# A change to a kernel

A Trainium2 kernel in Tile. Each change is traced through the code before it is run; then its result is given, and at the end why.

## The inputs

From the reference program:

~~~python
D_MODEL = 1024
BATCH = 1
SEQ = 256
DEPTH = 2
N_EVEN = (DEPTH + 1) // 2
N_ODD = DEPTH // 2
A_HEADS = 8
A_HEAD_DIM = 64
A_WIDTH = A_HEADS * A_HEAD_DIM
MOBA_BLOCK = 256
MOBA_TOPK = 3
Q_CHUNK = 64
ROPE_THETA = 10000.0
B_HEADS = 8
B_HEAD_K = 32
B_HEAD_V = 64
B_KEY_WIDTH = B_HEADS * B_HEAD_K
B_VAL_WIDTH = B_HEADS * B_HEAD_V
GLA_GATE_RANK = 16
GLA_GATE_NORM = 16.0
GLA_CHUNK = 64
MIX_WIDTH = A_WIDTH + B_VAL_WIDTH
EVEN_PROJ = 3 * A_WIDTH + 2 * B_KEY_WIDTH + B_VAL_WIDTH + GLA_GATE_RANK + B_VAL_WIDTH
EVEN_SPLITS = (
    A_WIDTH,
    2 * A_WIDTH,
    3 * A_WIDTH,
    3 * A_WIDTH + B_KEY_WIDTH,
    3 * A_WIDTH + 2 * B_KEY_WIDTH,
    3 * A_WIDTH + 2 * B_KEY_WIDTH + B_VAL_WIDTH,
    3 * A_WIDTH + 2 * B_KEY_WIDTH + B_VAL_WIDTH + GLA_GATE_RANK,
)
D_RNN = D_MODEL
RG_BLOCKS = 4
RG_BLOCK_W = D_RNN // RG_BLOCKS
RG_CONV = 4
LRU_C = 8.0
D_FF = 3 * D_MODEL
FFN_CONV = 3
NORM_EPS = 1e-6
NEG_INF = -1e30
_first_inputs = first_inputs
CHUNK = 64
def setup_inputs(seed=0):
    out = dict(first_inputs(seed))
    for name, value in second_inputs(seed + 1).items():
        if name != "x":
            out[name + "_2"] = value
    return out
def setup_inputs(seed=0):
    import zlib
    import numpy as np
    out = dict(_drawn_inputs(seed))
    spreads = {}
    factors = {'ffn_norm_g': 4.688,
     'od_b_a': 200.0,
     'od_b_x': 200.0,
     'ffn1_pre_2': 3.134,
     'ffn1_post_2': 4.589,
     'b_gate_2': 35.186,
     'b_pool_group_2': 8.0,
     'pool_scale_2': 10.591,
     'ffn2_pre_2': 3.468,
     'ffn2_post_2': 5.11,
     'od_conv_b': 49.92,
     'od_w_a': 39.024,
     'od_w_x': 24.424,
     'od_lambda': 35.2,
     'mix_post_2': 2.769,
     'od_w_in': 8.0,
     'od_conv_w': 8.0,
     'od_w_out': 8.0}
    for name, (base, spread) in spreads.items():
        noise = np.random.default_rng([zlib.crc32(name.encode()), seed]).standard_normal(out[name].shape)
        drawn = base * np.exp(spread * noise) if base else spread * noise
        out[name] = __import__('jax').numpy.asarray(drawn.astype(out[name].dtype))
    for name, factor in factors.items():
        out[name] = (out[name] * factor).astype(out[name].dtype)
    return out
~~~

## The kernel

This version passes the check below. Parts that the changes do not touch are left out, as marked.

~~~python
import math
from contextlib import ExitStack
import numpy as np
import concourse.bass as bass
import concourse.tile as tile
from concourse import mybir
F32 = mybir.dt.float32
F32R = mybir.dt.float32r
I32 = mybir.dt.int32
AF = mybir.ActivationFunctionType
ALU = mybir.AluOpType
AX = mybir.AxisListType
P = 128
T = 256
D = 1024
DFF = 3072
DFF2 = 2816
EPS = 1e-6
WINDOWS = (2, 4, 8, 16)
LEVELS = (32, 16, 8, 4, 2, 1, 0)
LRU_C = 8.0
def _matrices(stages):
    seq = []
    def block(w, kt, j, c0=0):
        for k0 in range(0, kt, 8):
            seq.append((w, k0, min(8, kt - k0), c0 + 256 * j, 256))
    def tail(w, kt):
        for j in range(4):
            block(w, kt, j)
    for st in stages:
        if st == "even":
            seq.append(("ev_in", 0, 8, 0, 128))
            for j in range(12):
                block("ev_in", 8, j, 128)
            for k0 in (0, 4):
                for c in (0, 512):
                    seq.append(("ev_out", k0, 4, c, 512))
        elif st == "odd":
            for j in (4, 5, 6, 7):
                block("od_in", 8, j)
            seq.append(("od_ax", 0, 8, 0, 256))
            seq.append(("od_ax", 8, 8, 0, 256))
            for j in range(4):
                block("od_in", 8, j)
            tail("od_out", 8)
        elif st.startswith("cffn"):
            l = st[-1]
            for j in range(12):
                block("up" + l, 8, j)
                block("up" + l, 8, 12 + j)
            tail("down" + l, 24)
        elif st.startswith("ffn"):
            n, l = st[3], st[-1]
            for j in range(11):
                block(f"gu{n}{l}", 8, j)
                block(f"gu{n}{l}", 8, 11 + j)
            tail(f"dn{n}{l}", 22)
        elif st.startswith("mix"):
            l = st[-1]
            for j in range(4):
                for g in (1, 2, 0):
                    block("zin" + l, 8, 4 * g + j)
            for j in (3, 2, 1, 0):
                block("zin" + l, 8, 12 + j)
            for j in range(4):
                block("zin" + l, 8, 16 + j)
                block("zin" + l, 8, 20 + j)
                if j == 0:
                    block("pg" + l, 8, 0)
                else:
                    block("po" + l, 8, j - 1)
                block("co" + l, 8, j)
            block("po" + l, 8, 3)
            tail("wo" + l, 8)
    return seq
STAGES = ("even", "cffn0", "odd", "cffn1", "final",
          "ffn10", "mix0", "ffn20", "ffn11", "mix1", "ffn21")
def _ev_columns():
    gk = list(range(2560, 2576)) + [-1] * 112
    bq = list(range(1536, 1792))
    bk = list(range(1792, 2048))
    aq = list(range(0, 512))
    ak = list(range(512, 1024))
    av = list(range(1024, 1536))
    bv = list(range(2048, 2560))
    og = list(range(2576, 3088))
    return gk + bq + bk + bv + aq[:256] + ak[:256] + aq[256:] + ak[256:] + av + og
_VECS = [("mix_g0", 8), ("mix_g1", 8), ("ffn_g0", 8), ("ffn_g1", 8), ("final_g", 8),
         ("gk_b", 2), ("gla_g", 4), ("od_cw", 32), ("od_cb", 8), ("od_ba", 8), ("od_bx", 8),
         ("od_lam", 8), ("cw0", 144), ("cw1", 144), ("cb0", 48), ("cb1", 48)]
for _l in "01":
    _VECS += [("f1pre" + _l, 8), ("f1post" + _l, 8), ("mpre" + _l, 8), ("mpost" + _l, 8),
              ("f2pre" + _l, 8), ("f2post" + _l, 8), ("bgate" + _l, 16), ("cv" + _l, 24),
              ("bpg" + _l, 8), ("psc" + _l, 8)]
_VOFF = {}
_n = 0
for _k, _w in _VECS:
    _VOFF[_k] = (_n, _w)
    _n += _w
NV = _n
NV1 = _VOFF["gk_b"][0]
_CSTS = [("ident", 128), ("ones", 1), ("inv", 64), ("perm", 128), ("cos", 256), ("sin", 256),
         ("mask", 256), ("scan", 256), ("lev", 32 * len(LEVELS) + 32), ("bones", 2), ("bmask", 256)]
_COFF = {}
_n = 0
for _k, _w in _CSTS:
    _COFF[_k] = (_n, _w)
    _n += _w
NCST = _n
NC1 = _COFF["perm"][0]
def _constants():
    c = {}
    p = np.arange(P)
    t = np.arange(T)
    c["ident"] = np.eye(P)
    c["ones"] = np.ones((P, 1))
    c["inv"] = np.tile(np.concatenate([1.0 / np.minimum(np.arange(1, 17), w) for w in WINDOWS]), (P, 1))
    c["perm"] = (p[:, None] == (p[None, :] ^ 32)) * 1.0
    inv = (np.float32(10000.0) ** (-np.arange(32, dtype=np.float32) / np.float32(32))).astype(np.float32)
    ang = (t.astype(np.float32)[None, :] * inv[p % 32][:, None]).astype(np.float32)
    c["cos"] = np.cos(ang)
    c["sin"] = np.sin(ang) * np.where(p % 64 < 32, -1.0, 1.0)[:, None]
    c["mask"] = np.concatenate([np.zeros((P, P)), np.where(p[None, :] <= p[:, None], 0.0, -1e30)], 1)
    c["scan"] = np.tile((t % 64 != 0) * 1.0, (P, 1))
    s, q = p % 64, np.arange(64)
    lev = []
    for m in LEVELS:
        if m == 0:
            lev.append(s[:, None] == q[None, :])
        else:
            same = (s[:, None] // (2 * m)) == (q[None, :] // (2 * m))
            ok = same & (s[:, None] % (2 * m) < m) & (q[None, :] % (2 * m) >= m)
            lev.append(ok[:, q % (2 * m) >= m])
    c["lev"] = np.concatenate(lev, 1) * 1.0
    c["bones"] = (p[:, None] // 64 == np.arange(2)[None, :]) * 1.0
    c["bmask"] = (p[:, None] // 32 == np.arange(256)[None, :] // 64) * 1.0
    return np.concatenate([c[k].reshape(P, w) for k, w in _CSTS], 1).astype(np.float32)
def _pack(inp, stages):
    f = {k: np.ascontiguousarray(v) for k, v in inp.items()}
    ev = np.concatenate([f["ev_w_in"][0], np.zeros((D, 1), np.float32)], 1)
    mats = {"ev_in": ev[:, _ev_columns()], "ev_out": f["ev_w_out"][0], "od_in": f["od_w_in"][0],
            "od_ax": np.concatenate([f[k][0][g:g + 2].reshape(512, 256)
                                     for g in (0, 2) for k in ("od_w_a", "od_w_x")]),
            "od_out": f["od_w_out"][0]}
    for l in range(2):
        mats[f"up{l}"] = f["ffn_w_up"][l]
        mats[f"down{l}"] = f["ffn_w_down"][l]
        for n in "12":
            mats[f"gu{n}{l}"] = f[f"ffn{n}_w_gate_up_2"][l]
            mats[f"dn{n}{l}"] = f[f"ffn{n}_w_down_2"][l]
        mats[f"zin{l}"] = f["w_in_2"][l]
        mats[f"co{l}"] = f["w_conv_out_2"][l]
        mats[f"po{l}"] = f["w_pool_out_2"][l]
        mats[f"wo{l}"] = f["w_o_2"][l]
        mats[f"pg{l}"] = f["w_pool_group_2"][l].reshape(D, 256)
    parts = []
    for w, k0, kt, c0, nc in _matrices(stages):
        blk = mats[w][k0 * P:(k0 + kt) * P, c0:c0 + nc].reshape(kt, P, nc)
        parts.append(blk.transpose(1, 0, 2).reshape(-1))
    w = np.concatenate(parts)
    def vec(a):
        return a.reshape(-1, P).T
    def conv(a):
        return a.reshape(a.shape[0], -1, P).transpose(2, 1, 0).reshape(P, -1)
    v = {"final_g": vec(f["final_norm_g"]), "gk_b": vec(f["ev_b_gk2"][0]),
         "gla_g": vec(f["ev_gla_norm_g"][0]), "od_cw": conv(f["od_conv_w"][0]),
         "od_cb": vec(f["od_conv_b"][0]), "od_ba": vec(f["od_b_a"][0]), "od_bx": vec(f["od_b_x"][0]),
         "od_lam": vec(f["od_lambda"][0])}
    for l in range(2):
        v[f"mix_g{l}"] = vec(f["mix_norm_g"][l])
        v[f"ffn_g{l}"] = vec(f["ffn_norm_g"][l])
        v[f"cw{l}"] = conv(f["ffn_conv_w"][l])
        v[f"cb{l}"] = vec(f["ffn_conv_b"][l])
        v[f"f1pre{l}"] = vec(f["ffn1_pre_2"][l])
        v[f"f1post{l}"] = vec(f["ffn1_post_2"][l])
        v[f"mpre{l}"] = vec(f["mix_pre_2"][l])
        v[f"mpost{l}"] = vec(f["mix_post_2"][l])
        v[f"f2pre{l}"] = vec(f["ffn2_pre_2"][l])
        v[f"f2post{l}"] = vec(f["ffn2_post_2"][l])
        v[f"bgate{l}"] = vec(f["b_gate_2"][l])
        v[f"cv{l}"] = conv(f["conv_w_2"][l])
        v[f"bpg{l}"] = vec(f["b_pool_group_2"][l])
        v[f"psc{l}"] = vec(f["pool_scale_2"][l])
    vecs = np.concatenate([v[k] for k, _ in _VECS], 1)
    x = f["x"][0].T.reshape(8, P, T).transpose(1, 0, 2)
    return {"x": np.ascontiguousarray(x), "w": w, "vecs": np.ascontiguousarray(vecs),
            "gk2": f["ev_w_gk2"][0], "csts": _constants()}
HALVES = (slice(0, P), slice(P, T))
LAG = (2, 2)
WARM = (3, 8, 9)
class Norm:
    def __init__(self, k, count, done, fast):
        self.k, self.count, self.done, self.fast = k, count, done, fast
        self.st = None
        self.seen = 0
        self.acc = None
        self.rb = k.sp.tile([P, T], F32, tag="rb", name=k.name("rb"), bufs=4)
        self.r = k.sp.tile([P, 2], F32, tag="rr", name=k.name("rr"), bufs=4)
    def add(self, sq, n, to=8):
        k = self.k
        self.seen += n
        last = self.seen == 8
        if n == 2:
            if self.acc is None:
                self.acc = sq
            else:
                k.add(self.acc, self.acc, sq)
            if self.seen != to:
                return
            sq = self.acc
        k.task(self.rest(sq, n, last))
    def rest(self, sq, n, last):
        k = self.k
        yield
        first = self.st is None
        if first:
            self.st = k.bank([P, 512])
        for i in range(n):
            for hf, sl in enumerate(HALVES):
                k.matmul(self.st[:, hf:hf + 1], sq[:, i, sl], k.cst("ones"),
                         first and i == 0 and hf == 0, last and i == n - 1)
        if last:
            y = (k.rsqrt_act if self.fast else k.rsqrt)(self.st[:, 0:2], 2, self.count, self.r)
            if k.open:
                k.warm(WARM[1])
            yield
            b = self.st[:, T:2 * T]
            for hf, sl in enumerate(HALVES):
                k.matmul(b[:, sl], y[:, hf:hf + 1].to_broadcast([P, P]), k.ident, hf == 0, True)
            if k.open:
                k.warm(WARM[2])
            self.done(b)
class PreNorm:
    def __init__(self, k, gkey, fast):
        self.k, self.g = k, gkey
        self.norm = Norm(k, D, self.done, fast)
        self.h = k.rp.tile([P, 8, T], F32R, tag="xh", name=k.name("xh"))
        self.l = k.rp.tile([P, 8, T], F32R, tag="xl", name=k.name("xl"))
        self.src = [(self.h[:, i, :], self.l[:, i, :]) for i in range(8)]
        self.rb, self.r = self.norm.rb, self.norm.r
    def feed(self, t0, n, to=8):
        for t in range(t0, t0 + n):
            self.high(t)
        for t in range(t0, t0 + n):
            self.low(t)
        self.squares(t0, n, to)
    def high(self, t):
        k = self.k
        k.act(self.h[:, t, :], k.x[:, t, :], AF.Copy, scale=k.vec(self.g, t))
    def low(self, t):
        k = self.k
        k.stt(self.l[:, t, :], k.x[:, t, :], k.vec(self.g, t), self.h[:, t, :].bitcast(F32),
              ALU.mult, ALU.subtract)
    def squares(self, t0, n, to=8):
        k = self.k
        sq = k.u([P, n, T])
        k.act(sq, k.x[:, t0:t0 + n, :], AF.Square)
        self.norm.add(sq, n, to)
    def all_squares(self):
        k = self.k
        sq = []
        for t in range(0, 8, 2):
            yield
            sq.append(k.u())
            k.act(sq[-1], k.x[:, t:t + 2, :], AF.Square)
        yield
        for i in (1, 2, 3):
            k.add(sq[0], sq[0], sq[i])
        self.norm.seen = 8
        yield from self.norm.rest(sq[0], 2, True)
    ready = False
    def done(self, b):
        self.k.act(self.rb, b, AF.Copy)
        self.ready = True
class PostNorm:
    def __init__(self, k, gkey, half, nxt):
        self.k, self.nxt = k, nxt
        self.norm = Norm(k, D, self.done, True)
        self.hs = k.xp.tile([P, 8, T], F32, tag="hs", name=k.name("hs"))
        k.open += 1
        k.post = self.norm
        self.res = half is not None
        if half is not None and half != 1.0:
            self.g = k.small(8, "gh")
            k.ts(self.g, k.vec(gkey), half)
        else:
            self.g = k.vec(gkey)
        k.act(k.small(1, "dummy"), k.eps, AF.Sqrt)
    def evac(self, src, t0, n):
        k = self.k
        sq = k.u([P, n, T])
        k.act(sq, src, AF.Square)
        for i in range(n):
            k.act(self.hs[:, t0 + i, :], src[:, i, :], AF.Copy, scale=self.g[:, t0 + i:t0 + i + 1])
        self.norm.add(sq, n, 6)
    def feed(self, t0, n, to=6):
        self.evac(self.k.x[:, t0:t0 + n, :], t0, n)
    def done(self, b):
        k = self.k
        for t in range(9):
# ... lines 301 to 308 left out
            if t:
                self.nxt.low(t - 1)
        k.task(self.nxt.all_squares())
        k.open -= 1
class Residual:
    def __init__(self, k, nxt):
        self.k, self.nxt = k, nxt
    def evac(self, src, t0, n):
        k = self.k
        x = k.x[:, t0:t0 + n, :]
        k.add(x, src, x)
        self.nxt.feed(t0, n, 6)
class Output:
    def __init__(self, k, out):
        self.k, self.out = k, out
    def high(self, t):
        if t % 2:
            self.k.nc.sync.dma_start(self.out[:, t - 1:t + 1, :], self.k.x[:, t - 1:t + 1, :])
    def low(self, t):
        pass
    def feed(self, t0, n, to=8):
        for t in range(t0, t0 + n):
            self.high(t)
    def all_squares(self):
        yield
class Build:
    def __init__(self, ctx, tc, x, w, vecs, gk2, csts, out, stages):
        self.tc, self.nc = tc, tc.nc
        nc = tc.nc
        pool = lambda name, bufs=1, **kw: ctx.enter_context(tc.tile_pool(name=name, bufs=bufs, **kw))
        self.cp = pool("cp")
        self.wp = pool("wp", 3)
        self.rp = pool("rp")
        self.xp = pool("xp")
        self.up = pool("up", 13)
        self.sp = pool("sp", 4)
        self.ps = pool("ps", 8, space=bass.MemoryType.PSUM)
        self.n = 0
        self.w = w
        self.plan = _matrices(stages)
        self.offs = []
        o = 0
        for _, _, kt, _, ncol in self.plan:
            self.offs.append(o)
            o += P * kt * ncol
        self.raws, self.whs, self.wls = [], [], []
        self.nh = self.nl = 0
        self.taken = 0
        self.ahead = 2
        self.wq = None
        self.hold = False
        self.tasks = []
        self.sp8 = None
        self.open = 0
        with tc.manual_schedule():
            self.x = self.xp.tile([P, 8, T], F32, name="x")
            self.vt = self.cp.tile([P, NV], F32, name="vecs")
            self.c1 = self.cp.tile([P, NC1], F32, name="c1")
            nc.scalar.dma_start(self.vt[:, :NV1], vecs[:, :NV1])
            for j in range(4):
                nc.sync.dma_start(self.x[:, 2 * j:2 * j + 2, :], x[:, 2 * j:2 * j + 2, :])
                if j < 2:
                    self.load_half(0, j)
            for j in range(4):
                self.load_half(1 + j // 2, j % 2)
            nc.sync.dma_start(self.c1, csts[:, :NC1])
            nc.sync.dma_start(self.vt[:, NV1:], vecs[:, NV1:])
            self.gk2_d, self.csts_d = gk2, csts
            self.ident = self.cst("ident")
            self.eps = self.cp.tile([P, 1], F32, name="eps")
            nc.vector.memset(self.eps, EPS)
            self.act(self.small(1, "dummy"), self.eps, AF.Square)
            self.run(stages, out, ctx)
    def name(self, s):
        self.n += 1
        return f"{s}{self.n}"
    def u(self, shape=None):
        return self.up.tile(shape or [P, 2, T], F32, tag="u", name=self.name("u"))
    def small(self, n, tag="s"):
        return self.sp.tile([P, n], F32, tag=f"{tag}{n}", name=self.name(tag))
    def bank(self, shape=None):
        return self.ps.tile(shape or [P, 2, T], F32, tag="ps", name=self.name("ps"))
    def vec(self, key, i=None, n=1):
        o, w = _VOFF[key]
        if i is None:
            return self.vt[:, o:o + w]
        return self.vt[:, o + i:o + i + n]
    def cst(self, key):
        o, w = _COFF[key]
        if o < NC1:
            return self.c1[:, o:o + w]
        return self.c2[:, o - NC1:o - NC1 + w]
    def act(self, out, in_, func, **kw):
        self.nc.scalar.activation(out, in_, func, **kw)
    def tt(self, out, a, b, op):
        self.nc.vector.tensor_tensor(out, a, b, op=op)
    def mul(self, out, a, b):
        self.tt(out, a, b, ALU.mult)
    def add(self, out, a, b):
        self.tt(out, a, b, ALU.add)
    def stt(self, out, a, s, b, op0, op1):
        self.nc.vector.scalar_tensor_tensor(out, a, s, b, op0=op0, op1=op1)
    def ts(self, out, a, s1, s2=None, op0=ALU.mult, op1=ALU.add):
        if s2 is None:
            self.nc.vector.tensor_scalar(out, a, s1, None, op0=op0)
        else:
            self.nc.vector.tensor_scalar(out, a, s1, s2, op0=op0, op1=op1)
    def matmul(self, out, lhsT, rhs, start, stop):
        self.nc.tensor.matmul(out, lhsT, rhs, start=start, stop=stop, skip_group_check=True)
    def b2(self, rb):
        return rb[:, None, :].to_broadcast([P, 2, T])
    def task(self, g):
        self.tasks.append(g)
        self.step(g)
    def step(self, g):
        try:
            next(g)
        except StopIteration:
            self.tasks.remove(g)
    def slot(self):
        self.sl = getattr(self, 'sl', 0) + 1
        self.prepare()
        for g in list(self.tasks):
            self.step(g)
    def drain(self):
        while self.tasks:
            for g in list(self.tasks):
                self.step(g)
    def gated(self, g):
        nm = self.nm
        while not nm.ready:
            yield
        yield from g
    def settle(self):
        if self.open:
            st = self.post.st
            self.warm(WARM[0], st[:, T:2 * T])
        while self.open:
            for g in list(self.tasks):
                self.step(g)
        self.hold = False
    def warm(self, n, ps=None):
        wh = self.whs[self.taken] if self.taken < len(self.whs) else self.nm.h.rearrange("p k t -> p (k t)")
        if ps is None:
            ps = self.bank([P, T])
            start = True
        else:
            start = False
        for i in range(n):
            self.matmul(ps, wh[:, 0:P], wh[:, 0:T], start and i == 0, i == n - 1)
    def until(self, cond):
        while not cond():
            self.slot()
    def load(self, upto):
        while len(self.raws) < min(len(self.plan), upto):
            i = len(self.raws)
            _, _, kt, _, ncol = self.plan[i]
            n = kt * ncol
            raw = self.wp.tile([P, 2048], F32, tag="raw", name=self.name("raw"))
            src = self.w[self.offs[i]:self.offs[i] + P * n].rearrange("(p f) -> p f", p=P)
            self.nc.sync.dma_start(raw[:, :n], src)
            self.raws.append(raw)
    def load_half(self, i, h):
        _, _, kt, _, ncol = self.plan[i]
        n = kt * ncol
        if h == 0:
            self.raws.append(self.wp.tile([P, 2048], F32, tag="raw", name=self.name("raw")))
        src = self.w[self.offs[i]:self.offs[i] + P * n].rearrange("(p f) -> p f", p=P)
        c = slice(n // 2 * h, n // 2 * h + n // 2)
        self.nc.sync.dma_start(self.raws[i][:, c], src[:, c])
    def piece(self, q):
        i = q // 2
        _, _, kt, _, ncol = self.plan[i]
        n = kt * ncol // 2
        return i, slice(n * (q % 2), n * (q % 2) + n)
    def high(self):
        i, c = self.piece(self.nh)
        self.load(i + 3)
        if self.nh % 2 == 0:
            pool = self.wq if self.wq is not None and i % 4 == 3 else self.wp
            self.whs.append(pool.tile([P, 2048], F32R, tag="wh", name=self.name("wh")))
            self.wls.append(pool.tile([P, 2048], F32R, tag="wl", name=self.name("wl")))
        self.nc.scalar.copy(self.whs[i][:, c], self.raws[i][:, c])
        self.nh += 1
    def low(self):
        i, c = self.piece(self.nl)
        self.tt(self.wls[i][:, c], self.raws[i][:, c], self.whs[i][:, c].bitcast(F32), ALU.subtract)
        self.nl += 1
        if self.nl % 2 == 0:
            self.raws[i] = None
    def prepare(self):
        for _ in range(2):
            if self.nl < self.nh:
                self.low()
            goal = 2 * min(len(self.plan), self.taken + self.ahead)
            if not self.hold and self.nh < goal:
                self.high()
            if self.nh >= goal - 2:
                break
    def chunk(self, key, k0=0, c0=None):
        i = self.taken
        while self.nl < 2 * (i + 1):
            if self.nh < 2 * (i + 1):
                self.high()
# ... lines 513 to 520 left out
    def three(self, ps, wh, wl, xh, xl, start, stop):
        self.matmul(ps, wh, xh, start, False)
        self.matmul(ps, wh, xl, False, False)
        self.matmul(ps, wl, xh, False, stop)
    def block(self, key, src, j, evac, c0=0):
        kt = len(src)
        ps = self.bank()
        for k0 in range(0, kt, 8):
            wh, wl = self.chunk(key, k0, c0 + 256 * j)
            for m in range(2):
                c = slice(P * m, P * m + P)
                for k in range(min(8, kt - k0)):
                    xh, xl = src[k0 + k]
                    self.three(ps[:, m, :], wh[:, k, c], wl[:, k, c], xh, xl,
                               k0 + k == 0 and m == 0, k0 + k == kt - 1)
                self.slot()
        self.task(self.gated(evac(j, ps)))
    def first(self, src, blocks):
        self.ahead -= 1
# ... lines 540 to 555 left out
        for (_, j, evac), ps in zip(blocks, pss):
            self.task(self.gated(evac(j, ps)))
    def tail(self, key, src, evac):
        kt = 8 if callable(src) else len(src)
        def ev(j, ps):
            evac(ps, 2 * j, 2)
            return
            yield
# ... lines 564 to 569 left out
        src = [get(k) for k in range(kt)]
        self.block(key, src, 2, ev)
        pss = [self.bank([P, 1, T]) for _ in range(2)]
        for k0 in range(0, kt, 8):
            wh, wl = self.chunk(key, k0, 768)
            end = k0 + 8 >= kt
            if end and self.open:
                while self.nl < 2 * min(len(self.plan), self.taken + self.ahead):
                    self.prepare()
                self.hold = True
# ... lines 580 to 587 left out
    def pairs(self, wh, wl, row, src, g):
        ps = self.bank()
        for m in range(2):
            c = slice(P * m, P * m + P)
            for k in range(2):
                xh, xl = src[2 * g + k]
                self.three(ps[:, m, :], wh[:, row + k, c], wl[:, row + k, c], xh, xl,
                           m == 0 and k == 0, k == 1)
        return ps
    def parts(self, y, out, key):
        h = self.fp.tile([P, 2, T], F32R, tag="f", name=self.name("f"))
        l = self.fp.tile([P, 2, T], F32R, tag="f", name=self.name("f"))
        self.act(h, y, AF.Copy)
        yield
        self.tt(l, y, h.bitcast(F32), ALU.subtract)
        for i in range(2):
            out[2 * key + i] = (h[:, i, :], l[:, i, :])
    def operands(self, d):
        def get(k):
            self.until(lambda: k in d)
            return d[k]
        return get
# ... lines 610 to 638 left out
    def run(self, stages, out, ctx):
# ... lines 640 to 646 left out
        def sink(i):
            if i == len(stages):
                return Output(self, out), None
            if stages[i] == "final":
                nxt, nm = sink(i + 1)
                return PostNorm(self, "final_g", None, nxt), nm
            prev = stages[i - 1] if i else ""
            nm = PreNorm(self, names[stages[i]], prev.startswith(("final", "ffn", "mix")))
            return nm, nm
# ... lines 656 to 666 left out
        sq = nm.all_squares()
        self.task(sq)
        self.step(sq)
        self.step(sq)
# ... lines 671 to 680 left out
    def later(self, ctx):
        self.fp = ctx.enter_context(self.tc.tile_pool(name="fp", bufs=24))
        self.wq = ctx.enter_context(self.tc.tile_pool(name="wq", bufs=1))
        self.ahead = 3
    def residual(self, mk):
        nxt, self.nm2 = mk()
        return Residual(self, nxt).evac
    def postnorm(self, gkey, half, mk):
        nxt, self.nm2 = mk()
        return PostNorm(self, gkey, half, nxt).evac
    def scaled(self, nm, ps):
        z = self.u()
        self.mul(z, ps, self.b2(nm.rb))
        return z
    def conv_first(self, z, y, wkey, taps, j, bias=None):
        for i in range(2):
            n = 2 * j + i
            w = self.vec(wkey, n * taps + taps - 1)
            if bias:
                self.act(y[:, i, :], z[:, i, :], AF.Identity, scale=w, bias=self.vec(bias, n))
            else:
                self.act(y[:, i, :], z[:, i, :], AF.Copy, scale=w)
    def conv_rest(self, z, y, wkey, taps, j):
        for d in range(1, taps):
            for i in range(2):
                n = 2 * j + i
                self.stt(y[:, i, d:], z[:, i, :T - d], self.vec(wkey, n * taps + taps - 1 - d),
                         y[:, i, d:], ALU.mult, ALU.add)
    def cffn(self, st, nm, mk):
# ... lines 710 to 712 left out
        def evac(j, ps):
# ... lines 714 to 723 left out
            yield
            while j - 12 not in us:
                yield
            self.mul(y, y, us.pop(j - 12))
# ... lines 728 to 734 left out
    def lazy(self, d, n):
        get = self.operands(d)
        class L:
            def __len__(s):
                return n
            def __getitem__(s, k):
                return get(k)
        return L()
    def ffn(self, st, nm, mk):
# ... lines 744 to 746 left out
        def evac(j, ps):
            if j < 11:
# ... lines 749 to 754 left out
                return
            while j - 11 not in gs:
                yield
            y = self.u()
# ... lines 759 to 767 left out
    def mixer(self, st, nm, mk):
        l = st[-1]
        ya, d, pool, mix = {}, {}, {}, {}
        src = nm.src
        zin = "zin" + l
        keep = {}
        def evac_c(j, ps):
            if "rb2" not in keep:
                keep["rb2"] = self.sp.tile([P, T], F32, tag="rb", name=self.name("rb"), bufs=4)
                self.mul(keep["rb2"], nm.rb, nm.rb)
            c = self.u()
            self.mul(c, ps, self.b2(keep["rb2"]))
            keep["c", j - 4] = c
            return
            yield
        def evac_v(j, ps):
            z = keep.pop(("c", j - 8))
            self.mul(z, ps, z)
            y = self.u()
            self.conv_first(z, y, "cv" + l, 3, j - 8)
            yield
            self.conv_rest(z, y, "cv" + l, 3, j - 8)
            self.mul(y, y, self.b2(nm.rb))
            keep["y", j - 8] = y
        def evac_b(j, ps):
            while ("y", j) not in keep:
                yield
            y = keep.pop(("y", j))
            self.mul(y, ps, y)
            yield
            yield from self.parts(y, ya, j)
        self.first(src, [(zin, 4, evac_c), (zin, 8, evac_v)])
        self.block(zin, src, 0, evac_b)
        for j in range(1, 4):
            self.block(zin, src, 4 + j, evac_c)
            self.block(zin, src, 8 + j, evac_v)
            self.block(zin, src, j, evac_b)
        def evac_p(jj, ps):
# ... lines 806 to 808 left out
            s, sh = p, 1
            while sh < win:
                yield
                s2 = self.u()
# ... lines 813 to 825 left out
        def gate(base, off):
            def f(j, ps):
                z = self.scaled(nm, ps)
                yield
                for i in range(2):
                    self.act(z[:, i, :], z[:, i, :], AF.Sigmoid,
                             bias=self.vec("bgate" + l, off + 2 * (j - base) + i))
                keep[off, j - base] = z
            return f
        def evac_pg(g, ps):
            y = self.u()
            for m in range(2):
                self.ts(y[:, m, :], ps[:, m, :], self.vec("bpg" + l, 2 * g + m),
                        self.vec("psc" + l, 2 * g + m), ALU.add, ALU.mult)
            yield
            yield from self.parts(y, pool, g)
        def evac_co(j, ps):
            while (0, j) not in keep:
                yield
            z = keep.pop((0, j))
            self.mul(z, ps, z)
            keep["co", j] = z
        def evac_po(j, ps):
            while (8, j) not in keep or ("co", j) not in keep:
                yield
            z = keep.pop((8, j))
            self.mul(z, ps, z)
            self.add(z, z, keep.pop(("co", j)))
            yield
            yield from self.parts(z, mix, j)
        for j in range(4):
            self.block(zin, src, 16 + j, gate(16, 0))
            self.block(zin, src, 20 + j, gate(20, 8))
            if j == 0:
                ws = self.chunk("pg" + l)
                for g in (3, 2, 1, 0):
                    self.until(lambda: 2 * g + 1 in d)
                    ps = self.pairs(*ws, 2 * g, d, g)
                    if g % 2 == 0:
                        self.slot()
                    self.task(evac_pg(g, ps))
            else:
                self.block("po" + l, self.lazy(pool, 8), j - 1, evac_po)
# ... lines 869 to 871 left out
    def softplus8(self):
        lam = self.vec("od_lam")
        s8 = lambda: self.small(8, "o")
        c8 = lambda n: self.cp.tile([P, 8], F32, name=n)
# ... lines 876 to 909 left out
    def odd(self, st, nm, mk):
        if self.sp8 is None:
            self.task(self.softplus8())
            self.drain()
        sp8, nsp8 = self.sp8
        xc, xcf, ys, gs, hs = {}, {}, {}, {}, {}
        src = nm.src
        aa = self.xp.tile([P, 8, T], F32, tag="hs", name="od_a")
        def evac_x(j, ps):
            j -= 4
            z = self.scaled(nm, ps)
            y = self.u()
            self.conv_first(z, y, "od_cw", 4, j, "od_cb")
            yield
            self.conv_rest(z, y, "od_cw", 4, j)
            xcf[j] = y
            yield
            yield from self.parts(y, xc, j)
        rs, ivs = {}, {}
        def evac_g(j, ps):
            z = self.scaled(nm, ps)
            yield
            while "sqrt" not in rs:
                yield
            self.act(z, z, AF.Gelu_apprx_tanh)
            yield
            while j not in hs:
                yield
            self.mul(z, z, hs[j])
            yield
            yield from self.parts(z, ys, j)
        def gate(g, pa, px):
            r, iv = self.u(), self.u()
            for m in range(2):
                self.act(r[:, m, :], pa[:, m, :], AF.Sigmoid, bias=self.vec("od_ba", 2 * g + m))
                self.act(iv[:, m, :], px[:, m, :], AF.Sigmoid, bias=self.vec("od_bx", 2 * g + m))
            yield
            self.mul(iv, iv, xcf[g])
            rs[g], ivs[g] = r, iv
        def recur(g0):
            while g0 + 1 not in rs:
                yield
            pair = (g0, g0 + 1)
# ... lines 953 to 977 left out
        def gates(g0):
            wh, wl = self.chunk("od_ax", 4 * g0)
            for g in (g0, g0 + 1):
                self.until(lambda: 2 * g + 1 in xc)
                o = 2 * (g - g0)
                pa = self.pairs(wh, wl, o, xc, g)
                px = self.pairs(wh, wl, 4 + o, xc, g)
                self.slot()
                self.task(gate(g, pa, px))
            self.task(recur(g0))
        self.first(src, [("od_in", 4, evac_x), ("od_in", 5, evac_x)])
        self.block("od_in", src, 6, evac_x)
# ... lines 990 to 995 left out
    def even(self, st, nm, mk):
        nc = self.nc
        with ExitStack() as ctx:
            mp = ctx.enter_context(self.tc.tile_pool(name="mp", bufs=1))
            self.fp = ctx.enter_context(self.tc.tile_pool(name="ep", bufs=8))
            c2 = mp.tile([P, NCST - NC1], F32, name="c2")
            self.c2 = c2
            gk2 = mp.tile([16, 256], F32, name="gk2")
            nc.sync.dma_start(gk2, self.gk2_d)
            self.load(3)
            nc.sync.dma_start(c2, self.csts_d[:, NC1:])
            self.even_body(nm, mk, mp, gk2)
    def even_body(self, nm, mk, mp, gk2):
        nc = self.nc
        rb, src = nm.rb, nm.src
        mt = lambda name, shape=None: mp.tile(shape or [P, 2, T], F32, name=name)
        sh = lambda tag, bufs, name: mp.tile([P, 2, T], F32, tag=tag, bufs=bufs, name=name)
        E = self.E = {}
        cat = {}
        ps = self.bank([P, T])
        wh, wl = self.chunk("ev_in")
        for k in range(8):
            self.three(ps, wh[:, k, :], wl[:, k, :], src[k][0], src[k][1], k == 0, k == 7)
        self.slot()
        self.slot()
        b = mt("b")
        bq, bk = mt("bq"), mt("bk")
        def decay():
            zg = mt("zg", [16, T])
            while not nm.ready:
                yield
            self.mul(zg, ps[0:16, :], rb[0:16, :])
            yield
            pg = self.bank()
            for i in range(2):
                self.matmul(pg[:, i, :], gk2[:, P * i:P * i + P], zg, i == 0, True)
            lz, la = self.u(), self.u()
            for i in range(2):
                self.act(lz[:, i, :], pg[:, i, :], AF.Identity, bias=self.vec("gk_b", i))
            self.act(la, lz, AF.Abs)
            self.act(la, la, AF.Exp, scale=-1.0)
            self.act(la, la, AF.Ln, bias=1.0)
            yield
            self.stt(la, lz, 0.0, la, ALU.min, ALU.subtract)
            for i in range(2):
                nc.vector.tensor_tensor_scan(b[:, i, :], self.cst("scan"), la[:, i, :], 0.0,
                                             op0=ALU.mult, op1=ALU.add)
            E["b"] = True; print('b', self.sl, self.taken)
        def evac_bq(j, ps):
            self.stt(bq, ps, float(32 ** -0.5), self.b2(rb), ALU.mult, ALU.mult)
            return
            yield
        def evac_bk(j, ps):
            self.mul(bk, ps, self.b2(rb))
            E["bk"] = True; print('bk', self.sl, self.taken)
            return
            yield
        self.task(decay())
        self.block("ev_in", src, 0, evac_bq, P)
        self.block("ev_in", src, 1, evac_bk, P)
        cr, sr = self.cst("cos"), self.cst("sin")
        def rope():
            while not nm.ready:
                yield
            self.mul(cr, cr, rb)
            self.mul(sr, sr, rb)
        self.task(rope())
        qk = {}
        A = mt("A", [P, 4, 4, 64])
        nc.gpsimd.memset(A, 0.0)
        self.task(self.gla_scores(bq, bk, b, A))
        def evac_rope(j, ps):
            z = self.u()
            self.act(z, ps, AF.Copy)
            yield
            pz = self.bank()
            self.matmul(pz, self.cst("perm"), z, True, True)
            q = sh("qk", 4, f"qk{j}")
            self.mul(q, z, self.b2(cr))
            yield
            t = self.u()
            self.mul(t, pz, self.b2(sr))
            self.add(q, q, t)
            qk[j - 4] = q
            if j % 2:
                self.task(self.attention(qk[j - 5], q, (j - 5) // 2))
        pT = mp.tile([P, 8, 3, P], F32, tag="big", name="pT")
        E["pT"] = pT
        va, vb = {}, {}
        def evac_v(dst, tag, j):
            def f(ps):
                t = sh(tag, 2, f"{tag}{j}")
                for hf in range(2):
                    self.act(t[:, hf, :], ps[:, hf, :], AF.Copy, scale=nm.r[:, hf:hf + 1])
                dst[j] = t
                return
                yield
            return f
        for j in range(2):
            self.block_tok("ev_in", src, evac_v(vb, "vb", j))
        og = {}
        self.task(self.gla_states(bq, bk, b, vb, mp))
        self.task(self.gla_out(bq, b, vb, A, og, mp, cat))
        for j in range(4, 8):
            self.block("ev_in", src, j, evac_rope, P)
        for j in range(2):
            self.block_tok("ev_in", src, evac_v(va, "va", j))
        for j in range(2):
            self.task(self.attention_values(va, j, cat))
        def evac_og(j, ps):
            j -= 10
            z = self.u()
            self.mul(z, ps, self.b2(rb))
            yield
            self.act(z, z, AF.Silu)
            og[j] = z
        self.task(self.softplus8())
        self.block("ev_in", src, 10, evac_og, P)
        self.block("ev_in", src, 11, evac_og, P)
        evac = self.residual(mk)
        pss = [self.bank() for _ in range(4)]
        for k0 in (0, 4):
            for c in range(2):
                wh, wl = self.chunk("ev_out", k0, 512 * c)
                for m in range(4):
                    j = 2 * c + m // 2
                    cc = slice(P * m, P * m + P)
                    for k in range(4):
                        self.until(lambda: k0 + k in cat)
                        xh, xl = cat[k0 + k]
                        self.three(pss[j][:, m % 2, :], wh[:, k, cc], wl[:, k, cc], xh, xl,
                                   k0 + k == 0 and m % 2 == 0, k0 + k == 7)
                    if m % 2:
                        self.slot()
                        if k0:
                            if j < 3:
                                evac(pss[j], 2 * j, 2)
                            else:
                                for i in range(2):
                                    evac(pss[j][:, i:i + 1, :], 6 + i, 1)
    def block_tok(self, key, src, evac):
        ps = self.bank()
        wh, wl = self.chunk(key)
        for hf, s in enumerate(HALVES):
            for k in range(8):
                xh, xl = src[k]
                self.matmul(ps[:, hf, :], xh[:, s], wh[:, k, :], hf == 0 and k == 0, False)
                self.matmul(ps[:, hf, :], xl[:, s], wh[:, k, :], False, False)
                self.matmul(ps[:, hf, :], xh[:, s], wl[:, k, :], False, k == 7)
            self.slot()
        self.task(evac(ps))
    def attention(self, q, k, lo):
        for qt in (1, 0):
            for par in range(2):
                self.task(self.attention_group(q, k, lo, qt, par))
                yield
    def attention_group(self, q, k, lo, qt, par):
        nc = self.nc
        nk = P * (qt + 1)
        rows = slice(64 * par, 64 * par + 64)
        ps = self.bank([P, 2, nk])
        for i in range(2):
            self.matmul(ps[:, i, :], q[rows, i, P * qt:P * qt + P], k[rows, i, 0:nk], i == 0, True)
        yield
        s = self.u([P, 2, nk])
        mk = self.cst("mask")[:, T - nk:][:, None, :].to_broadcast([P, 2, nk])
        self.stt(s, ps, 0.125, mk, ALU.mult, ALU.add)
        mx, nmx = self.small(2, "mx"), self.small(2, "nmx")
        nc.vector.tensor_reduce(mx, s, axis=AX.X, op=ALU.max)
        self.ts(nmx, mx, -1.0)
        yield
        sm = self.small(2, "sm")
        for i in range(2):
            self.act(s[:, i, :], s[:, i, :], AF.Exp, bias=nmx[:, i:i + 1], accum_out=sm[:, i:i + 1])
        yield
        rc = self.small(2, "rc")
        nc.vector.reciprocal(rc, sm)
        self.mul(s, s, rc[:, :, None].to_broadcast([P, 2, nk]))
        yield
        pt = self.bank([P, 2, qt + 1, P])
        for i in range(2):
            for kt in range(qt + 1):
                nc.tensor.transpose(pt[:, i, kt, :], s[:, i, P * kt:P * kt + P], self.ident)
        yield
        pT = self.E["pT"]
        h0 = 4 * lo + par
        self.act(pT[:, h0:h0 + 3:2, qt:2 * qt + 1, :], pt, AF.Copy)
        self.E["soft"] = self.E.get("soft", 0) + 1; print('soft', self.sl, self.taken)
    def attention_values(self, va, j, cat):
        pT = self.E["pT"]
        while self.E.get("soft", 0) < 4 + 4 * j or j not in va:
            yield
        yield
        ps = self.bank()
        first = [True, True]
        for i in range(2):
            for hh in range(2):
# ... lines 1193 to 1198 left out
                first[hh] = False
        print('av', j, self.sl, self.taken)
        y = self.u()
        self.act(y, ps, AF.Copy)
        yield
        yield from self.parts(y, cat, j)
    def gla_scores(self, bq, bk, b, A):
        nc = self.nc
        E = self.E
        while "b" not in E or "bk" not in E:
            yield
        def operands(m):
            e = self.u()
            v = lambda t: t.rearrange("p i (n h m) -> p (i n) h m", h=2, m=m)
            ev, bv, qv, kv = v(e), v(b), v(bq), v(bk)
            ref = bv[:, :, 0, m - 1:m].to_broadcast([P, T // m, m])
            self.tt(ev[:, :, 0, :], ref, bv[:, :, 0, :], ALU.subtract)
            self.tt(ev[:, :, 1, :], bv[:, :, 1, :], ref, ALU.subtract)
            yield
            self.act(e, e, AF.Exp, scale=1.0 / 16.0)
            yield
            self.mul(ev[:, :, 0, :], ev[:, :, 0, :], kv[:, :, 0, :])
            self.mul(ev[:, :, 1, :], ev[:, :, 1, :], qv[:, :, 1, :])
            return e
        def levels(group):
            ops = []
            for m in group:
                if m:
                    e = yield from operands(m)
                    ops.append((e, e))
                else:
                    ops.append((bk, bq))
            yield
            nq = 64 if group == (0,) else 32
            pss = [self.bank([P, len(group), 4, nq]) for _ in range(4)]
            for x, (m, (kk, qq)) in enumerate(zip(group, ops)):
                for cc in range(2):
                    for ti in range(2):
                        for par in range(2):
                            c = slice(64 * (2 * cc + par), 64 * (2 * cc + par) + 64)
                            for r in range(4):
                                rows = slice(32 * r, 32 * r + 32)
                                q = qq[rows, ti, c]
                                if m:
                                    q = q.rearrange("p (n h m) -> p n h m", h=2, m=m)[:, :, 1, :]
                                self.matmul(pss[r][64 * par:64 * par + 64, x, 2 * cc + ti, :],
                                            kk[rows, ti, c], q, x == 0 and cc == 0 and ti == 0, True)
                yield
            for x, m in enumerate(group):
                li = LEVELS.index(m)
                lev = self.cst("lev")[:, 32 * li:32 * li + nq].bitcast(I32)
                for r in range(4):
                    if m:
                        o = A[:, r, :, :].rearrange("p g (n h m) -> p g n h m", h=2, m=m)[:, :, :, 1, :]
                        nc.vector.copy_predicated(
                            o, lev.rearrange("p (n m) -> p n m", m=m)[:, None].to_broadcast([P, 4, 32 // m, m]),
                            pss[r][:, x].rearrange("p g (n m) -> p g n m", m=m))
                    else:
                        nc.vector.copy_predicated(A[:, r, :, :], lev[:, None, :].to_broadcast([P, 4, 64]),
                                                  pss[r][:, x])
                E["levels"] = E.get("levels", 0) + 1; print('LV', m, self.sl, self.taken)
        for group in ((32, 16), (8, 4), (2, 1), (0,)):
            self.task(levels(group))
            for _ in range(LAG[0]):
                yield
    def gla_states(self, bq, bk, b, vb, mp):
        nc = self.nc
        E = self.E
        while "b" not in E:
            yield
        mt = lambda name, shape=None: mp.tile(shape or [P, 2, T], F32, name=name)
        ch = lambda t: t.rearrange("p i (c s) -> p (i c) s", s=64)
        ks = self.u()
        last = ch(b)[:, :, 63:64].to_broadcast([P, 8, 64])
        self.tt(ch(ks), last, ch(b), ALU.subtract)
        yield
        qs = mt("qs")
        dl = mt("dl", [P, 2, 4])
        self.act(ks, ks, AF.Exp, scale=1.0 / 16.0)
        self.act(qs, b, AF.Exp, scale=1.0 / 16.0)
        yield
        self.mul(ks, ks, bk)
        nc.vector.tensor_copy(dl, qs.rearrange("p i (c s) -> p i c s", s=64)[:, :, :, 63])
        self.mul(qs, qs, bq)
        yield
        while 1 not in vb:
            yield
        sts = self.xp.tile([P, 8, T], F32, tag="hs", name="gla_s")
        pk = self.bank([P, 2, 2, P])
        for i in range(2):
            for hf in range(2):
                nc.tensor.transpose(pk[:, i, hf, :], ks[:, i, P * hf:P * hf + P], self.ident)
        yield
        kT = sts[:, 0:2, :].rearrange("p i (h t) -> p i h t", h=2)
        self.act(kT, pk, AF.Copy)
        yield
        S = []
        for c in range(3):
            Sp = sts[:, 2 * c + 2:2 * c + 4, :]
            par, hf = c % 2, c // 2
            rows = slice(64 * par, 64 * par + 64)
            pn = self.bank()
            for i in range(2):
                self.matmul(pn[:, i, :], kT[rows, i, hf, :], vb[i][rows, hf, :], i == 0, True)
            yield
            bm = self.b2(self.cst("bmask"))
            if c == 0:
                self.mul(Sp, pn, bm)
            else:
                tmp = self.u()
                self.mul(tmp, pn, bm)
                for i in range(2):
                    self.stt(Sp[:, i, :], S[-1][:, i, :], dl[:, i, c:c + 1], tmp[:, i, :], ALU.mult, ALU.add)
            S.append(Sp)
        E["S"], E["qs"] = S, qs; print('S', self.sl, self.taken)
    def gla_out(self, bq, b, vb, A, og, mp, cat):
        nc = self.nc
        E = self.E
        while "S" not in E or E.get("levels", 0) < len(LEVELS):
            yield
        S, qs = E["S"], E["qs"]
        yield
        print('gla_out', self.sl, self.taken)
        po = [self.bank([P, 4, 2, 64]) for _ in range(2)]
        for par in range(2):
            first = True
            for cc in (1, 0):
                c = 2 * cc + par
                rows = slice(64 * par, 64 * par + 64)
                cs = slice(64 * c, 64 * c + 64)
                for f in range(4):
                    i = f // 2
                    o = po[par][:, f, cc, :]
                    if c:
                        self.matmul(o, S[c - 1][:, i, P * (f % 2):P * (f % 2) + P], qs[:, i, cs], first, False)
                        first = False
                    for hh in range(2):
                        h = 2 * f + hh
                        self.matmul(o[64 * hh:64 * hh + 64, :],
                                    vb[i][rows, cc, 64 * (h % 4):64 * (h % 4) + 64],
                                    A[rows, h % 4, 2 * cc + i, :], False, True)
        yield
        o = [self.u() for _ in range(2)]
        for j in range(2):
            ov = o[j].rearrange("p f (c a s) -> p f c a s", a=2, s=64)
            for par in range(2):
                self.act(ov[:, :, :, par, :], po[par][:, 2 * j:2 * j + 2], AF.Copy)
        sq = [self.u() for _ in range(2)]
        for j in range(2):
            self.act(sq[j], o[j], AF.Square)
        for _ in range(LAG[1]):
            yield
        st = self.bank([P, 2, 4, 2])
        for hf in range(2):
            for f in range(4):
                self.matmul(st[:, hf, f, :], sq[f // 2][:, f % 2, P * hf:P * hf + P], self.cst("bones"),
                            hf == 0 and f == 0, True)
        r = self.small(16, "r")
        self.rsqrt(st.rearrange("p a b c -> p (a b c)"), 16, 64, r)
        rw = []
        for j in range(2):
            rw.append(self.u())
            for hf in range(2):
                nc.vector.tensor_copy(
                    rw[j][:, hf].rearrange("p (a v) -> p a v", v=64),
                    r[:, 8 * hf + 4 * j:8 * hf + 4 * j + 4, None].to_broadcast([P, 4, 64]))
        for _ in range(LAG[1]):
            yield
        ys = []
        for j in range(2):
            pb = self.bank()
            for i in range(2):
                for hf in range(2):
                    self.matmul(pb[:, i, P * hf:P * hf + P],
                                rw[j][:, hf, P * i:P * i + P], self.ident,
                                i == 0 and hf == 0, True)
            y = self.u()
            for i in range(2):
# ... lines 1377 to 1380 left out
        for j in range(2):
            while j not in og:
                yield
            self.mul(ys[j], ys[j], og[j]); print('og', self.sl, self.taken)
            yield from self.parts(ys[j], cat, 2 + j)
def build(tc, x, w, vecs, gk2, csts, out, stages=STAGES):
    with ExitStack() as ctx:
        Build(ctx, tc, x, w, vecs, gk2, csts, out, stages)
def kernel(**inputs):
# ... lines 1390 to 1395 left out
    for k, a in arrays.items():
        a = np.ascontiguousarray(a)
        feed[f"in_{k}_dram"] = a
        args.append(nc.dram_tensor(f"in_{k}_dram", a.shape, mybir.dt.from_np(a.dtype), kind="ExternalInput").ap())
    args.append(nc.dram_tensor("out_0_dram", (P, 8, T), F32, kind="ExternalOutput").ap())
# ... lines 1401 to 1406 left out
~~~

## The check

Each version is built for the chip and then run in the instruction-level simulator with its race detector on. The run must end, and the outputs must be finite and agree with the reference within bounds. A version can fail by a data race, a semaphore race, a deadlock, NaN or inf, wrong values, a read of memory that it has not written, or a refusal by the build. The simulator fills memory that was never written with NaN and refuses most reads of bytes that still belong to an earlier tile. Tile gives a tile its slot at its first write; tiles of one tag take their slots in the order in which the code first writes them, while other ready work may be reordered; a deadlock over slots is found when the kernel is built.

## Change 1, to the kernel above

~~~diff
--- before.py
+++ after.py
@@ -84,7 +84,7 @@
     av = list(range(1024, 1536))
     bv = list(range(2048, 2560))
     og = list(range(2576, 3088))
-    return gk + bq + bk + bv + aq[:256] + ak[:256] + aq[256:] + ak[256:] + av + og
+    return gk + bq + bk + aq[:256] + ak[:256] + aq[256:] + ak[256:] + bv + av + og
 _VECS = [("mix_g0", 8), ("mix_g1", 8), ("ffn_g0", 8), ("ffn_g1", 8), ("final_g", 8),
          ("gk_b", 2), ("gla_g", 4), ("od_cw", 32), ("od_cb", 8), ("od_ba", 8), ("od_bx", 8),
          ("od_lam", 8), ("cw0", 144), ("cw1", 144), ("cb0", 48), ("cb1", 48)]
@@ -1076,9 +1076,9 @@
             t = self.u()
             self.mul(t, pz, self.b2(sr))
             self.add(q, q, t)
-            qk[j - 4] = q
+            qk[j - 2] = q
             if j % 2:
-                self.task(self.attention(qk[j - 5], q, (j - 5) // 2))
+                self.task(self.attention(qk[j - 3], q, (j - 3) // 2))
         pT = mp.tile([P, 8, 3, P], F32, tag="big", name="pT")
         E["pT"] = pT
         va, vb = {}, {}
@@ -1091,13 +1091,13 @@
                 return
                 yield
             return f
-        for j in range(2):
-            self.block_tok("ev_in", src, evac_v(vb, "vb", j))
         og = {}
         self.task(self.gla_states(bq, bk, b, vb, mp))
         self.task(self.gla_out(bq, b, vb, A, og, mp, cat))
-        for j in range(4, 8):
+        for j in range(2, 6):
             self.block("ev_in", src, j, evac_rope, P)
+        for j in range(2):
+            self.block_tok("ev_in", src, evac_v(vb, "vb", j))
         for j in range(2):
             self.block_tok("ev_in", src, evac_v(va, "va", j))
         for j in range(2):
@@ -1281,8 +1281,6 @@
         nc.vector.tensor_copy(dl, qs.rearrange("p i (c s) -> p i c s", s=64)[:, :, :, 63])
         self.mul(qs, qs, bq)
         yield
-        while 1 not in vb:
-            yield
         sts = self.xp.tile([P, 8, T], F32, tag="hs", name="gla_s")
         pk = self.bank([P, 2, 2, P])
         for i in range(2):
@@ -1291,6 +1289,8 @@
         yield
         kT = sts[:, 0:2, :].rearrange("p i (h t) -> p i h t", h=2)
         self.act(kT, pk, AF.Copy)
+        while 1 not in vb:
+            yield
         yield
         S = []
         for c in range(3):
~~~

### Trace

1. Hunks.
 - `_ev_columns`: bv moves behind the four aq/ak blocks. It alters packed weight columns only.
 - `evac_rope`: dict keys `qk[j - 2]`, `qk[j - 3]` and `lo = (j - 3) // 2`.
 - `even_body`: the vb `block_tok` loop moves below the rope loop, which is now `range(2, 6)`. This touches tags "vb", "qk", "u", "ps".
 - `gla_states`: the wait `while 1 not in vb` moves from before `pk` to after the `kT` copy. This touches tag "hs", one bank and the u tile `ks`.

2. Do columns and consumers agree? After 128 gk columns, the 256-wide blocks are now: 0 bq, 1 bk, 2 aq lo, 3 ak lo, 4 aq hi, 5 ak hi, 6–7 bv, 8–9 av, 10–11 og. `_matrices` still emits j = 0..11 in order. The calls are block 0, 1; block 2..5; `block_tok` four times (vb, vb, va, va); block 10, 11. `block_tok` takes the next chunk by `self.chunk(key)`, so it receives 6, 7 for vb and 8, 9 for va. `block` asks for `c0 + 256 * j` = 128 + 512 for j = 2, the third block's offset. The body of `chunk` is partly left out, but key and offset match the plan in every call. Column width totals are unchanged.

3. Rope indices. j=2 stores `qk[0]`; j=3 stores `qk[1]` and starts attention(`qk[0]`, q, 0). j=4 stores `qk[2]`; j=5 starts attention(`qk[2]`, q, 1). Gated tasks are stepped in list order and j=2 starts two slots before j=3, so `qk[0]` exists. Tag "qk" has 4 buffers for 4 tiles. `h0 = 4 * lo + par` gives rows 0,2 / 1,3 / 4,6 / 5,7 of pT, as before.

4. Is `vb` written before it is read? In `gla_states`, the first read is `vb[i][rows, hf, :]` inside the c loop, for i = 0, 1. The moved wait stands before that loop, and `evac_v` sets `dst[j]` after emitting its two copies, vb0 before vb1. `gla_out` reads `vb` only after `E["S"]`, which `gla_states` sets last. These close the early-read question. `vb` is a dict defined above the task creation, and `pT` is set before any attention starts.

5. Does "hs" clash? `sts` now gets its slot at the earlier `kT` write. No printed holder of "hs" precedes it: even opens the program and uses `Residual`, while `od_a` comes afterwards. `kT` occupies rows 0:2 and the S states rows 2:8, so holding it across the wait overwrites nothing. `pk` is released by the copy before the wait rather than being opened after it.

6. Slot schedule, assuming b and bk are ready at slot 6. Rope blocks take slots 7–14, vb 15–18, va 19–22, og 23–26. `gla_states` emits `pk` at 9, `kT` at 10, leaves the wait at 19 and sets S about 23. `gla_out` opens `po` at 24. Can a Python loop fail to end? `until(lambda: k0 + k in cat)` keeps stepping tasks; attention finishes near 24, then `attention_values`, while og is stored by about 27. Every awaited key has a producer already emitted.

7. Could banks deadlock, now that attention overlaps the score levels? Group starts are 6, 8, 10, 12. Groups (8,4) and (0,) both open four banks near slot 13, beside a block bank, `pz` and attention's `ps`. This exceeds 8 code-live banks. The old order had the same two groups beside a rope block, `pk` and `pz`, at the same slots. The newly coinciding tiles are attention's, released by `self.stt(s, ps, 0.125, ...)`, which needs no further bank. Group banks are released by `copy_predicated` after matmuls whose operands are u tiles, again needing no later bank. Other ready work may be reordered past a waiting write, so the wait is finite.

8. Could "u" deadlock over 13 slots? Around slot 14, tiles held are about two e of group (8,4), two of (2,1), two or three s, and z and t of rope: about nine. `ks` now dies at its transposes near slot 9 instead of crossing the vb wait. Late: two og, two o, two sq, two rw, two ys and up to two attention-value y make at most 12, and sq ends at the `st` matmuls before ys opens. There is no ring of holders.

9. Late banks. `pss` holds four during ev_out while `gla_out` needs `po` (2), `st` (1) and `pb` (up to 2), each drained by copies or vector work. Four remain for them. "f" tiles: four `parts` calls times two equals 8, the pool's size. Parts of `gla_out` and `attention_values` are left out; their producers did not change.

10. Weighing. Layout, call order and keys were shifted together, and the wait still precedes the first `vb` read. The riskiest new access is the `pn` matmul on `vb`, closed by the moved `while 1 not in vb`. The remaining risk is bank pressure between levels and attention, where no cycle appears. The forecast is a pass.

Verdict before the run: it passes the check (chance of passing: 88 in 100).

### Result

The version deadlocked.

~~~text
DeadlockException: Deadlock detected!
Tile raw109_944 (needed by I-945, InstDMACopy from kernel.py::469) is waiting for a slot of tag 'raw' of pool 'wp' (bufs=3); all of that tag's slots are held by raw56_492, raw66_577, raw83_732.
Tile ps96_794 (needed by I-798, InstMatmult from kernel.py::417) is waiting for a slot of tag 'ps' of pool 'ps' (bufs=8); all of that tag's slots are held by ps86_745, ps87_746, ps88_747, ps89_748, ps90_782, ps93_791, ps94_792, ps95_793.
If the tiles on a line above must be live at the same time, raise bufs= for their tag or give some of them another tag.
  line 1401, in kernel: with tile.TileContext(nc) as tc:
~~~

## Trying a fix

I-798 is the fourth matmul of level group (0,): `ps93` to `ps96` are its banks. `ps86` to `ps89` are (8,4)'s and `ps90` attention's third score bank. Matching the numbers puts this in slot 14, with the first group started in slot 7. (8,4) and (0,) both take four banks there, all eight. The moved rope loop now starts attention in slot 12, so `ps90` makes nine. Its `self.stt(s, ps, 0.125, ...)` follows (0,)'s `copy_predicated` on VectorE, which needs I-798; (8,4)'s copies follow too. `raw109` is likely a consequence. A repair must stop two groups holding banks together. Running (0,) first does so: it needs only bq and bk, and `gla_out` counts all levels. More lag would also work, but would place its banks amid attention's.

~~~diff
--- before.py
+++ after.py
@@ -1258,5 +1258,5 @@
                                                   pss[r][:, x])
                 E["levels"] = E.get("levels", 0) + 1; print('LV', m, self.sl, self.taken)
-        for group in ((32, 16), (8, 4), (2, 1), (0,)):
+        for group in ((0,), (32, 16), (8, 4), (2, 1)):
             self.task(levels(group))
             for _ in range(LAG[0]):
~~~

Group (0,) holds banks in slots 8 to 9, before attention; the others open at 14, 16 and 18, each after its predecessor's copies. Counted in code order, four level banks, a block bank, `pz`, attention's score and transpose banks and `pn` peak at eight in slots 14 to 20. The masks are disjoint, so the order of writes to A is free. The u tiles stay near nine of 13. The exact peak of eight is the main risk. Chance of passing: 83 in 100.

The patched version passed the check.

The run confirms that the reordered groups end the deadlock; it tests neither the slot numbers nor the predicted peak of eight, nor whether more lag would work, and the patched version was not run on a chip. The patch cures the fault for the check and keeps the whole change; it gives up an early start, since the three paired groups open two slots later. "A repair must stop two groups holding banks together" is too strong: starting attention later would also serve.

## Why change 1 failed

TensorE runs its matmuls in program order, as the Trainium skill's TensorE page states. Under `tc.manual_schedule()` a matmul that waits for a bank holds back every matmul emitted behind it, (8, 4)'s second pass included. A bank is safe to wait for when the instructions that free it, and all that they need, stand behind neither the waiting matmul nor anything that needs it.

Before the change the vb loop took four slots ahead of the rope blocks, so attention opened its first bank only after the slot in which (8, 4) and (0,) coincide. The two groups' eight banks then fitted the pool, because every other bank opened ahead of (0,)'s in code order, such as the rope block's and `pz`, was freed by an instruction that waits for none of (0,)'s matmuls.

On a chip. The build stops while the instructions are being ordered, so no program exists and nothing reaches a chip.

The trace in hindsight. Step 7 went wrong. It found that (8, 4) and (0,) open together and, with the banks beside them, exceed eight, then closed with "again needing no later bank" and "Other ready work may be reordered past a waiting write, so the wait is finite". It did not trace the `yield` after each `x` in `levels`, which puts the second pass behind (0,)'s matmuls.

It also took the attention release to be free of dependence. An `attention_group` that opens its bank in the slot where the two groups coincide stands behind (0,) in `tasks`, so a slot later its `stt` is emitted after that group's copies.

Step 7 was right that attention's tiles are what newly coincides, and wrong that this is harmless. Step 10 repeated the error with "no cycle appears". Two smaller slips in step 7 did not decide the case: its group starts are one slot early, since `b` is stored in slot 7, and the operands of (0,) are `bk` and `bq`, which are not u tiles. The patched version takes (0,) out of that slot.

To carry over. When blocks are moved so that generator tasks overlap differently, list by slot every PSUM bank opened. Where the count passes the pool's size, check whether any matmul or copy needed to free a held bank stands, on its own engine, behind the waiting matmul or behind an instruction that needs that matmul.
